# A change to a kernel

A Trainium2 kernel in raw Bass. Each change is traced through the code before it is run; then its result is given, and at the end why.

## The inputs

From the reference program:

~~~python
D_MODEL = 1024
BATCH = 1
SEQ = 256
DEPTH = 1
D_MIX = D_MODEL
D_POOL = D_MIX // 2
POOL_WINDOWS = (2, 4, 8, 16)
N_POOL_GROUPS = len(POOL_WINDOWS)
POOL_GROUP = D_POOL // N_POOL_GROUPS
D_ATTN = D_MIX - D_POOL
HEAD_DIM = 64
N_HEADS = D_ATTN // HEAD_DIM
DILATED_PATTERNS = ((128, 1), (512, 4), (2048, 16))
Q_BLOCK = 128
N_EXPERTS = 32
TOP_K = 4
D_EXPERT = D_MODEL
SWIGLU_LIMIT = 7.0
SWIGLU_ALPHA = 1.702
EPS = 1e-5
NEG_INF = -1e30
kernel_name = 'hybrid_pool_dilated_attn_moe'
_drawn_inputs = setup_inputs
def setup_inputs(seed: int = 0) -> dict:
    key = jax.random.key(seed)
    ks = jax.random.split(key, 14)
    f32 = jnp.float32
    d_in = D_POOL + 3 * D_ATTN
    nrm = lambda k, shape, scale: jax.random.normal(k, shape, f32) * scale
    return {
        'x': nrm(ks[0], (BATCH, SEQ, D_MODEL), 1.0),
        'g_mix': 1.0 + nrm(ks[1], (DEPTH, D_MODEL), 0.02),
        'w_in': nrm(ks[2], (DEPTH, D_MODEL, d_in), D_MODEL ** -0.5),
        'w_pool': nrm(ks[3], (DEPTH, N_POOL_GROUPS, POOL_GROUP, POOL_GROUP), POOL_GROUP ** -0.5),
        'pool_scale': 1.0 + nrm(ks[4], (DEPTH, D_POOL), 0.02),
        'w_out': nrm(ks[5], (DEPTH, D_MIX, D_MODEL), D_MIX ** -0.5),
        'g_ffn': 1.0 + nrm(ks[6], (DEPTH, D_MODEL), 0.02),
        'w_router': nrm(ks[7], (DEPTH, D_MODEL, N_EXPERTS), D_MODEL ** -0.5),
        'b_router': nrm(ks[8], (DEPTH, N_EXPERTS), 0.01),
        'w_gu': nrm(ks[9], (DEPTH, N_EXPERTS, D_MODEL, 2 * D_EXPERT), D_MODEL ** -0.5),
        'b_gu': nrm(ks[10], (DEPTH, N_EXPERTS, 2 * D_EXPERT), 0.01),
        'w_down': nrm(ks[11], (DEPTH, N_EXPERTS, D_EXPERT, D_MODEL), D_EXPERT ** -0.5),
        'b_down': nrm(ks[12], (DEPTH, N_EXPERTS, D_MODEL), 0.01),
        'g_final': 1.0 + nrm(ks[13], (D_MODEL,), 0.02),
    }
def setup_inputs(seed=0):
    import zlib
    import numpy as np
    out = dict(_drawn_inputs(seed))
    spreads = {}
    factors = {'b_gu': 8.0, 'b_down': 8.0, 'g_final': 2.745}
    for name, (base, spread) in spreads.items():
        noise = np.random.default_rng([zlib.crc32(name.encode()), seed]).standard_normal(out[name].shape)
        drawn = base * np.exp(spread * noise) if base else spread * noise
        out[name] = __import__('jax').numpy.asarray(drawn.astype(out[name].dtype))
    for name, factor in factors.items():
        out[name] = (out[name] * factor).astype(out[name].dtype)
    return out
~~~

## The kernel

This version passes the check below. Parts that the changes do not touch are left out, as marked.

~~~python
from contextlib import ExitStack
import concourse.bass as bass
import numpy as np
from concourse import mybir
F32 = mybir.dt.float32
F32R = mybir.dt.float32r
I32 = mybir.dt.int32
U32 = mybir.dt.uint32
ALU = mybir.AluOpType
ACT = mybir.ActivationFunctionType
AX = mybir.AxisListType
P = 128
T, D = 256, 1024
TT = T // P
DC = D // P
# ... lines 16 to 20 left out
E, K, FE = 32, 4, 1024
LIMIT, ALPHA, EPS = 7.0, 1.702, 1e-5
NEG = -1e30
SLOTS = 64
# ... lines 25 to 33 left out
PAIRS = E // 2
ROUND_TRIPLES = (6, 5, 5, 0)
MORE = sum(ROUND_TRIPLES)
_AT, _n = {}, 0
for _name, _w in (("ident", P), ("earlier", P), ("ones", P), ("slots", SLOTS), ("experts", E),
                  ("limits", 4), ("triples", 4), ("lncount0", P), ("lncount1", 2 * P), ("invcount", 4 * PAD),
                  ("fold", E)):
# ... lines 41 to 43 left out
def constants():
# ... lines 45 to 49 left out
    put("ident", np.eye(P))
    put("earlier", r[:, None] < r[None, :])
    put("ones", np.ones((P, P)))
    put("fold", np.tile(np.eye(E), (P // E, 1)))
    put("slots", np.tile(np.arange(SLOTS) + 1, (P, 1)))
    put("experts", np.tile(np.arange(E), (P, 1)))
    put("triples", np.tile(ROUND_TRIPLES, (P, 1)))
    put("limits", np.tile([SLOTS, 2 * SLOTS, 3 * SLOTS, T], (P, 1)))
    diff = np.arange(T)[:, None] - np.arange(T)[None, :]
# ... lines 59 to 64 left out
def hybrid_layer(nc, x, g_mix, w_in, w_pool, pool_scale, w_out, g_ffn, w_router, b_router,
                 w_gu, b_gu, w_down, b_down, g_final, consts, out):
    KB = 1024
    with ExitStack() as ctx:
# ... lines 69 to 73 left out
        def at(name, shape, dt, off):
            size = 4
            for s in shape[1:]:
                size *= s
            assert off + size <= arena_bytes, (name, off, size)
            return nc.alloc_sbuf_tensor_at(name, shape, dt, offset=base + off)
        W = PAD + T
# ... lines 81 to 84 left out
        xT = at("xT", [P, DC, 2, SLOTS], F32, 168 * KB)
        gu = at("gu", [P, FE], F32, 172 * KB)
# ... lines 87 to 97 left out
        disp = at("disp", [P, TT, 2, SLOTS], F32, 192 * KB + 256)
# ... lines 99 to 113 left out
        hTh = at("hTh", [P, DC, T], F32R, 168 * KB)
        hTl = at("hTl", [P, DC, T], F32R, 176 * KB)
# ... lines 116 to 119 left out
        mixh = [at("mixh0", [P, DC // 2, T], F32R, 168 * KB), at("mixh1", [P, DC // 2, T], F32R, 176 * KB)]
        mixl = [at("mixl0", [P, DC // 2, T], F32R, 172 * KB), at("mixl1", [P, DC // 2, T], F32R, 180 * KB)]
        pooled = at("pooled", [P, 4, T], F32, 64 * KB)
        wpool = at("wpool", [P, 4, P], F32, 68 * KB)
        wsA = at("wsA", [P, 4, W], F32, 70 * KB)
        wsB = at("wsB", [P, 3, W], F32, 70 * KB + 16 * W)
        sm1 = at("sm1", [P, H, 2 * P], F32, 77 * KB + 512)
        sm0 = at("sm0", [P, H, P], F32, 85 * KB + 512)
        uT = at("uT", [P, 4, W], F32, 184 * KB)
        qT = at("qT", [P, 4, T], F32, 188 * KB + 256)
# ... lines 130 to 136 stand in the diff
        weighted = at("weighted", [P, TT, K, E], F32, 183 * KB)
        top = [0]
        def small(name, shape, dt=F32):
            size = 4
            for s in shape[1:]:
                size *= s
            top[0] += (size + 31) // 32 * 32
            return at(name, shape, dt, top[0] - (size + 31) // 32 * 32)
        top[0] = 197 * KB + 4 * TT * H * (HD + 1)
        cst = small("cst", [P, N_CONST])
        wrt = small("wrt", [P, DC, E])
        rsb = small("rsb", [P, T])
        brt = small("brt", [P, E])
# ... lines 150 to 154 left out
        gT = small("gT", [P, DC])
# ... lines 156 to 160 left out
        top[0] = 197 * KB
        lg = small("lg", [P, TT, E])
# ... lines 163 to 169 left out
        mask = small("mask", [P, TT, E])
        comb = small("comb", [P, TT, E])
        ssqh = small("ssqh", [P, 2])
        rank = small("rank", [P, TT, E])
        most = small("most", [P, 1])
        over = small("over", [P, 4])
        nover = small("nover", [P, 1])
        further = small("further", [P, 1], I32)
        cpair = small("cpair", [P, TT, 2])
        rpair = small("rpair", [P, TT, 2])
        biasT = small("biasT", [P, 2 * DC, E])
        assert top[0] <= 197 * KB + 4 * TT * H * (HD + 1)
        ps = ctx.enter_context(nc.psum_tensor("ps", [P, 8, 512], F32))
# ... lines 183 to 188 stand in the diff
            return cst[0:rows, lo:hi]
        def bc(ap, *dims):
            return ap.broadcast_to(list(dims))
        x_loaded = [sem(f"x_loaded{b}") for b in range(DC // 2)]
        half_used = sem("half_used")
        halves_loaded = [sem(f"halves_loaded{r}") for r in range(2)]
        early_loaded, extra_loaded = sem("early_loaded"), sem("extra_loaded")
# ... lines 196 to 209 left out
        bgu_loaded, bdown_loaded = sem("bgu_loaded"), sem("bdown_loaded")
# ... lines 211 to 213 left out
        squares, inv_ready, rstd_ready, scaled = sem("squares"), sem("inv_ready"), sem("rstd_ready"), sem("scaled")
# ... lines 215 to 230 left out
        projected, h2_turned, h2T_act, h2T_dve, logits = (
            sem("projected"), sem("h2_turned"), sem("h2T_act"), sem("h2T_dve"), sem("logits"))
# ... lines 233 to 236 left out
        rounds_ready, combT_ready, comb2_zeroed = sem("rounds_ready"), sem("combT_ready"), sem("comb2_zeroed")
        bdown_zeroed = sem("bdown_zeroed")
        unit_used = sem("unit_used")
        biasT_ready, bias_added = sem("biasT_ready"), sem("bias_added")
# ... lines 241 to 243 left out
        first_disp, disp_ready, gated_ready, gathered, xT_ready = (
            sem("first_disp"), sem("disp_ready"), sem("gated_ready"), sem("gathered"), sem("xT_ready"))
# ... lines 246 to 263 left out
        def _(sp):
# ... lines 265 to 285 left out
            sp.dma_start(brt[:], b_router.broadcast_to([P, E])).then_inc(router_loaded, 16)
            sp.dma_start(gT[:].rearrange("p (k r) -> p k r", r=4),
# ... lines 288 to 293 left out
            def load_gu(e, u, s, half):
                dst = raw[:, s:s + 2].rearrange("p b r n -> p (b r n)")
                src = w_gu[0, bass.ds(e, 1), 4 * u * P:4 * (u + 1) * P, :].rearrange("a (p r) n -> p (a r n)", r=4)
                sp.dma_start(dst, src).then_inc(gu_loaded[half][u], 16)
            def load_gu_piece(e, k, s, loaded):
                src = w_gu[0, bass.ds(e, 1), 4 * (k // 2) * P:4 * (k // 2 + 1) * P, :].rearrange("a (p r) n -> p (a r) n", r=4)
                sp.dma_start(raw[:, s], src[:, 2 * (k % 2):2 * (k % 2) + 2, :]).then_inc(loaded[k], 16)
            def load_half(e, r, s):
                src = w_gu[0, bass.ds(e, 1), 0:4 * P, :].rearrange("a (p r) n -> p (a r) n", r=4)
                sp.dma_start(raw[:, s, r, :], src[:, r, :]).then_inc(halves_loaded[r], 16)
            def load_down(e, u, s, loaded):
                src = w_down[0, bass.ds(e, 1), :, :].rearrange("a (p r) n -> p (a r) n", r=8)
                sp.dma_start(raw[:, s].rearrange("p b (r n) -> p (b r) n", r=2),
                             src[:, 4 * u:4 * u + 4, :]).then_inc(loaded[u], 16)
            def load_pieces(e, u, s):
                src = w_down[0, bass.ds(e, 1), :, :].rearrange("a (p r) n -> p (a r) n", r=8)
                for v in range(2):
                    sp.dma_start(raw[:, s, v, :].rearrange("p (r n) -> p r n", r=2),
                                 src[:, 4 * u + 2 * v:4 * u + 2 * v + 2, :]).then_inc((halves_loaded, piece_loaded)[u][v], 16)
# ... lines 313 to 318 left out
                                   for u in range(2))
            sp.dma_start(raw[:, 1:3].rearrange("p b r n -> p (b r) n")[:, 1:4, :], low_rows[:, 1:4, :]).then_inc(
                gu_loaded[0][0], 16)
            sp.wait_ge(half_used, 2)
            load_down(0, 1, 0, down_loaded[0])
            sp.wait_ge(win_used, 1)
# ... lines 325 to 331 stand in the diff
            sp.dma_start(early[:, 0, :], low_rows[:, 0, :]).then_inc(early_loaded, 16)
            sp.dma_start(early[:, 1, :], high_rows[:, 2, :]).then_inc(early_loaded, 16)
            load_gu_piece(1, 3, 7, second_loaded)
            sp.wait_ge(half_projected, 2)
            load_down(0, 0, 8, down_loaded[0])
            sp.wait_ge(projected, 3)
            load_gu_piece(1, 2, 6, second_loaded)
# ... lines 339 to 346 stand in the diff
            def iteration(j, third, last=False, small=None, small_next=None):
                i = number(j, third)
                a = pair_of(i) * 2
                nxt = pair_of(i + 1) * 2
                def at_(k):
                    return buffer(j, third, k)
# ... lines 353 to 376 left out
                        free(i, k + u)
                        load_pieces(a + 1, u, at_(k + u))
                else:
                    for u in range(DN_U):
                        down(a + 1, u, k + u, down_loaded[1])
                if not last:
# ... lines 383 to 388 stand in the diff
            for third in range(3):
                iteration(0, third)
            with sp.Fori(1, triples) as j:
                for third in range(3):
                    iteration(j, third)
            iteration(triples, 0)
            iteration(triples, 1, small_next=last_loaded)
            iteration(triples, 2, last=True)
            sp.wait_ge(unit_used, number(triples, 2) * ITER_U + PRE_U)
# ... lines 398 to 400 left out
            for h in range(2):
                sp.wait_ge(out_ready[1 + h], 1)
                sp.dma_start(out[0, P:T, h * 512:(h + 1) * 512], outs[:, 1, h * 512:(h + 1) * 512]).then_inc(stored, 16)
            sp.wait_ge(stored, 16 * (TT + 1))
        @block.gpsimd
        def _(pool):
# ... lines 407 to 420 left out
            for g, w in enumerate(WINDOWS):
                ins = pool.tensor_tensor(pooled[:, g, 0:PAD], window_sums(g)[:, PAD:2 * PAD],
                                         c_("invcount")[:, g * PAD:(g + 1) * PAD], ALU.mult)
# ... lines 424 to 432 left out
        def _(act):
# ... lines 434 to 437 left out
            act.activation(scrap[:, 0:1], c_("ident")[:, 0:1], ACT.Sqrt)
# ... lines 439 to 441 left out
            def turned_high(b):
                act.wait_ge(x_turned, b + 1)
                for c in (2 * b, 2 * b + 1):
                    ins = act.activation(hTh[:, c, :], ps[:, b, (c % 2) * T:(c % 2 + 1) * T], ACT.Copy,
# ... lines 446 to 471 left out
            act.activation(scrap[:, 1:2], c_("ident")[:, 0:1], ACT.Exp)
# ... lines 473 to 503 left out
            for j in range(4):
                act.wait_ge(attended, j + 1)
                act.activation(mixh[1][:, j, :], ps[:, ATT[j], 0:T],
                               ACT.Copy).then_inc(ymix_ready, 1)
            act.wait_ge(ypool_done, 1)
            for g in range(4):
                ins = act.activation(mixh[0][:, g, :], ps[:, 4 + g // 2, (g % 2) * T:(g % 2 + 1) * T], ACT.Copy,
# ... lines 511 to 513 left out
            act.activation(scrap[:, 2:3], c_("ident")[:, 0:1], ACT.Sqrt)
            def root(t):
                act.wait_ge(inv_ready, t + 2)
                act.activation(rs[:, t:t + 1], inv[:, t:t + 1], ACT.Sqrt).then_inc(rstd_ready, 1)
                act.wait_ge(rstd_ready, t + 2)
            def scale_half(t, u):
                act.activation(h2[:, t, u * 512:(u + 1) * 512].rearrange("p (r q) -> p q r", r=4),
                               acc[:, t, u * 512:(u + 1) * 512].rearrange("p (q r) -> p q r", r=4), ACT.Copy,
                               scale=rs[:, t:t + 1]).then_inc(scaled, 1)
            def copy_turned(count, t, c, n, bank):
                act.wait_ge(h2_turned, count)
# ... lines 525 to 531 stand in the diff
            act.activation(junk2[1][:, 0:512], acc[:, 1, 0:512], ACT.Square, accum_out=ssqh[:, 0:1]).then_inc(squares, 1)
            root(0)
            scale_half(0, 0)
# ... lines 535 to 545 stand in the diff
            act.wait_ge(top_ready, 1)
            for t in range(TT):
                act.activation(e4[:, t, :], v8[:, t, 0:K], ACT.Exp, bias=nv1[:, t:t + 1],
                               accum_out=s4[:, t:t + 1]).then_inc(exp4_done, 1)
            act.activation(scrap[:, 4:5], c_("ident")[:, 0:1], ACT.Sigmoid)
            def gu_copy(e, half, used):
                act.wait_ge(unit_used, used)
# ... lines 553 to 566 left out
            act.wait_ge(rounds_ready, 1)
            last_pair = act.snap(act.value_load(further[0:1, 0:1], min_val=0, max_val=MORE) * 3 + (PAIRS - 1))
# ... lines 569 to 571 left out
            def iteration(i, last):
# ... lines 573 to 579 left out
                else:
                    act.activation(scrap[:, 5:6], c_("ones")[:, 0:1], ACT.Sqrt)
# ... lines 582 to 597 left out
        def _(dve):
# ... lines 599 to 610 left out
            def turned_low(b):
                dve.wait_ge(hTh_ready, b + 1)
                for c in (2 * b, 2 * b + 1):
                    ins = dve.scalar_tensor_tensor(
                        out=hTl[:, c, :], in0=ps[:, b, (c % 2) * T:(c % 2 + 1) * T], scalar=vecT[:, c:c + 1],
                        in1=hTh[:, c, :].bitcast(F32), op0=ALU.mult, op1=ALU.subtract)
# ... lines 617 to 631 left out
            link(dve.tensor_scalar(inv[:], ssq[:], 1.0 / D, EPS, ALU.mult, ALU.add))
# ... lines 633 to 636 left out
            dve.tensor_scalar(rsq[:], rs[:], HD ** -0.5, None, ALU.mult)
            for t in range(TT):
                ins = dve.tensor_scalar(diag[:, t, :], c_("ident"), rs[:, t:t + 1], None, ALU.mult)
            ins.then_inc(diag_ready, 1)
            for c in range(5):
                win_rest(1, c)
                if c == 2:
                    dve.wait_ge(rsb_turned, 1)
                    dve.tensor_copy(rsb[:], ps[:, 2, 0:T]).then_inc(rsb_ready, 1)
            def by_rstd(out_, bank):
                return dve.tensor_tensor(out_, ps[:, bank:bank + 2, :].rearrange("p a (b t) -> p (a b) t", b=2),
                                         bc(rsb[:].rearrange("p (a t) -> p a t", a=1), P, 4, T), ALU.mult)
# ... lines 649 to 657 left out
            def mask_and_max(n, sm, bank, lncount, keys):
                dve.wait_ge(scores, n + 1)
                dve.scalar_tensor_tensor(
                    out=sm[:], in0=ps[:, bank:bank + H * keys // 512, :].rearrange("p a (b k) -> p (a b) k", k=keys),
                    scalar=rsq[:, 1 - n:2 - n], in1=bc(c_(lncount).rearrange("p (a k) -> p a k", a=1), P, H, keys),
                    op0=ALU.mult, op1=ALU.add).then_inc(masked, 1)
                dve.wait_ge(masked, n + 1)
                link(dve.tensor_reduce(mxs[:, n, :], sm[:], AX.X, ALU.max))
                dve.tensor_scalar(nmx[:, n, :], mxs[:, n, :], -1.0, None, ALU.mult).then_inc(max_ready, 1)
            dve.wait_ge(const_loaded, 16)
            def normalise(tile, sm, keys):
                dve.wait_ge(exp_done, tile + 1)
                link(dve.reciprocal(rden[:, tile, :], den[:, tile, :]))
                dve.tensor_tensor(sm[:], sm[:], bc(rden[:, tile, :].rearrange("p (h a) -> p h a", a=1), P, H, keys),
                                  ALU.mult).then_inc(normalised, 1)
# ... lines 673 to 688 left out
            dve.tensor_scalar(vau[:, 0], ps[:, 2, :].rearrange("p (h d) -> p h d", h=H), rs[:, 0:1], None,
                              ALU.mult).then_inc(v_ready, 1)
            copy_probs(5)
            for j in range(4):
                dve.wait_ge(ymix_ready, j + 1)
                dve.tensor_tensor(mixl[1][:, j, :], ps[:, ATT[j], 0:T],
                                  mixh[1][:, j, :].bitcast(F32), ALU.subtract).then_inc(ymix_dve, 1)
            dve.wait_ge(windows_summed, 1)
            for g, w in enumerate(WINDOWS):
                ins = dve.scalar_tensor_tensor(out=pooled[:, g, PAD:T], in0=window_sums(g)[:, 2 * PAD:W], scalar=1.0 / w,
                                               in1=uT[:, g, 2 * PAD:W], op0=ALU.mult, op1=ALU.subtract)
# ... lines 700 to 702 left out
            for g in range(4):
                dve.wait_ge(ypool_high, g // 2 + 1)
                ins = dve.scalar_tensor_tensor(
                    out=mixl[0][:, g, :], in0=ps[:, 4 + g // 2, (g % 2) * T:(g % 2 + 1) * T],
                    scalar=vecT[:, DC + g:DC + g + 1],
                    in1=mixh[0][:, g, :].bitcast(F32), op0=ALU.mult, op1=ALU.subtract)
# ... lines 709 to 714 left out
            def copy_turned(count, t, c, n, bank):
                dve.wait_ge(h2_turned, count)
                dve.tensor_copy(h2T[:, c:c + n, t * P:(t + 1) * P],
                                ps[:, bank, 0:n * P].rearrange("p (c t) -> p c t", c=n)).then_inc(h2T_dve, 1)
            def inverse_tile(t, count):
                dve.wait_ge(squares, count + 1)
                link(dve.tensor_scalar(inv[:, t:t + 1], ssq[:, t:t + 1], 1.0 / D, EPS, ALU.mult, ALU.add))
                dve.reciprocal(inv[:, t:t + 1], inv[:, t:t + 1]).then_inc(inv_ready, 1)
            def top(t):
                dve.wait_ge(logits, t + 1)
                dve.wait_ge(rstd_ready, t + 2)
                link(dve.scalar_tensor_tensor(out=lg[:, t, :], in0=ps[:, t, 0:E], scalar=rs[:, t:t + 1],
                                              in1=brt[:], op0=ALU.mult, op1=ALU.add))
                link(dve.max(v8[:, t, :], lg[:, t, :]))
                link(dve.max_index(i8[:, t, :], v8[:, t, :], lg[:, t, :]))
                link(dve.tensor_tensor(onehot[:, t], bc(c_("experts").rearrange("p (a e) -> p a e", a=1), P, K, E),
                                       bc(i8[:, t, 0:K].rearrange("p (k a) -> p k a", a=1), P, K, E), ALU.is_equal))
                dve.tensor_reduce(mask[:, t, :], onehot[:, t].rearrange("p k e -> p e k"), AX.X,
                                  ALU.add).then_inc(mask_ready, 1)
            def first_slots(t, counts):
                dve.wait_ge(ranked, t + 1)
                dve.wait_ge(mask_ready, t + 1)
                link(dve.scalar_tensor_tensor(out=rank[:, t, :], in0=counts, scalar=1.0, in1=mask[:, t, :],
                                              op0=ALU.add, op1=ALU.mult))
                return dve.tensor_tensor(disp[:, t, :, :],
                                         bc(c_("slots").rearrange("p (a s) -> p a s", a=1), P, 2, SLOTS),
                                         bc(rank[:, t, 0:2].rearrange("p (a b) -> p a b", b=1), P, 2, SLOTS), ALU.is_equal)
            def gather_copy(job, count):
                dve.wait_ge(gathered, count)
                dve.tensor_tensor(xT[:, 4 * job:4 * job + 4].rearrange("p c e s -> p c (e s)"),
                                  ps[:, M[job], :].rearrange("p (c s) -> p c s", c=4),
                                  bc(gT[:, 4 * job:4 * job + 4].rearrange("p (c a) -> p c a", a=1), P, 4, P),
                                  ALU.mult).then_inc(xT_ready, 1)
            dve.wait_ge(router_loaded, 48)
# ... lines 749 to 759 stand in the diff
            inverse_tile(0, 2)
            dve.wait_ge(projected, 3)
            for q in range(2):
                cols = slice(512 + q * 256, 768 + q * 256)
                dve.tensor_tensor(acc[:, 1, cols], ps[:, 3, q * 256:(q + 1) * 256], acc[:, 1, cols], ALU.add).then_inc(
# ... lines 765 to 784 stand in the diff
                                          op0=ALU.is_lt, op1=ALU.mult))
            link(dve.tensor_reduce(nover[:], over[:], AX.X, ALU.add))
            dve.tensor_copy(further[:], nover[:]).then_inc(rounds_ready, 1)
            link(dve.tensor_tensor(weighted[:].rearrange("p t k e -> p (t k) e"),
                                   onehot[:].rearrange("p t k e -> p (t k) e"),
                                   bc(g4[:].rearrange("p t (k a) -> p (t k) a", a=1), P, TT * K, E), ALU.mult))
            link(dve.tensor_reduce(comb[:], weighted[:].rearrange("p t k e -> p t e k"), AX.X, ALU.add))
            dve.wait_ge(comb2_zeroed, 1)
            for h in range(2):
                ins = dve.tensor_copy(comb2[:, :, h * SLOTS:h * SLOTS + E], comb[:])
# ... lines 795 to 798 left out
            def build_gated(count):
                dve.wait_ge(pair_copied, count)
                for t in range(TT):
                    for a in range(2):
                        ins = dve.tensor_scalar(gated[:, t, a, :, :],
                                                bc(c_("slots").rearrange("p (a s) -> p a s", a=1), P, 2, SLOTS),
                                                rpair[:, t, a:a + 1], cpair[:, t, a:a + 1], ALU.is_equal, ALU.mult)
                ins.then_inc(gated_ready, 1)
            def build_disp(e):
                for t in range(TT):
                    mine = rank[:, t, bass.ds(e, 2)].rearrange("p (a b) -> p a b", b=1)
                    ins = dve.tensor_tensor(disp[:, t, :, :],
                                            bc(c_("slots").rearrange("p (a s) -> p a s", a=1), P, 2, SLOTS),
                                            bc(mine, P, 2, SLOTS), ALU.is_equal)
# ... lines 813 to 822 left out
            dve.wait_ge(rounds_ready, 1)
            last_pair = dve.snap(dve.value_load(further[0:1, 0:1], min_val=0, max_val=MORE) * 3 + (PAIRS - 1))
            dve.wait_ge(comb_turned, 1)
            dve.tensor_copy(combT[:], ps[:, 4, 0:T].rearrange("p (t q) -> p t q", t=TT)).then_inc(combT_ready, 1)
            turned = ps[:, M[0]:M[0] + 2, :].rearrange("p a (m s) -> p (a m) s", s=SLOTS)
            def clip(n, e):
                dve.wait_ge(gu_turned, n + 1)
                dve.tensor_tensor(biased[:].rearrange("p m x s -> p (m x) s"), turned,
                                  bc(biasT[:, :, bass.ds(e, 1)], P, 2 * DC, SLOTS), ALU.add).then_inc(bias_added, 1)
# ... lines 832 to 834 left out
            def swiglu(e, half):
                dve.wait_ge(sig_done, e + 1)
                dve.tensor_tensor(sig[:], gate[:], sig[:], ALU.mult).then_inc(gsig_done, 1)
                dve.wait_ge(gsig_done, e + 1)
                dve.scalar_tensor_tensor(out=actT[:, half], in0=lin[:], scalar=1.0, in1=sig[:], op0=ALU.add,
                                         op1=ALU.mult).then_inc(act_ready, 1)
            def add_scattered(i, job):
# ... lines 842 to 848 stand in the diff
                if not isinstance(i, int):
                    for job in range(4):
                        add_scattered(i, job)
                dve.wait_ge(disp_turned, i + 1)
                dve.tensor_copy(dispT[:].rearrange("p a t q -> p (a t q)"), ps[:, M[0], :]).then_inc(dispT_ready, 1)
                mine = 0 if isinstance(i, int) else dve.snap(pair_of(i) * 2)
                if not last:
                    dve.wait_ge(pair_taken, i + 1)
                    e = 2 if isinstance(i, int) else dve.snap(pair_of(i + 1) * 2)
                    build_disp(e)
# ... lines 859 to 866 stand in the diff
                    clip(i * 2 + 2, e)
            iteration(0, False)
            with dve.Fori(1, last_pair) as i:
                iteration(i, False)
            iteration(last_pair, True)
            dve.wait_ge(unit_used, (last_pair + 1) * ITER_U)
# ... lines 873 to 878 left out
            def weigh(t, h):
                cols = slice(h * 512, (h + 1) * 512)
                return dve.scalar_tensor_tensor(out=outs[:, t, cols], in0=acc[:, t, cols], scalar=rs[:, t:t + 1],
                                                in1=gfin[:, cols], op0=ALU.mult, op1=ALU.mult)
# ... lines 883 to 885 left out
            dve.tensor_tensor(outs[:, 0, 0:512], acc[:, 0, 0:512], gfin[:, 0:512], ALU.mult).then_inc(out_weighted, 1)
# ... lines 887 to 893 left out
        def _(pe):
            def mm(out_, lhsT, rhs, start=True, stop=True, shared=False):
                return pe.matmul(out_, lhsT, rhs, start=start, stop=stop, skip_group_check=shared)
            pe.wait_ge(ident_loaded, 16)
            def turn_x(b):
                pe.wait_ge(x_loaded[b], 16)
                for c in (2 * b, 2 * b + 1):
                    for t in range(TT):
                        ins = pe.transpose(ps[:, b, (c % 2) * T + t * P:(c % 2) * T + (t + 1) * P],
                                           acc[:, t, c * P:(c + 1) * P], c_("ident"))
                ins.then_inc(x_turned, 1)
            for _ in range(3):
                mm(ps[:, 4, 0:P], c_("ident"), c_("ident"))
            turn_x(0)
            pe.wait_ge(vec_loaded, 48)
            pe.transpose(ps[:, 7, 0:2 * DC + 4], vecs[:], c_("ident", 2 * DC + 4)[:, 0:2 * DC + 4]).then_inc(vec_turned, 1)
            def by_channel(c, bank, h, column):
                last = c == DC - 1
                for j in range(4):
                    o = ps[:, bank + j // 2, (j % 2) * T:(j % 2 + 1) * T]
                    cols = slice(column + j * P, column + (j + 1) * P)
                    first = c == 0
                    mm(o, winh[h][c][:, cols], hTh[:, c, :], start=first and j % 2 == 0, stop=False, shared=True)
                    mm(o, winh[h][c][:, cols], hTl[:, c, :], start=False, stop=False, shared=True)
                    ins = mm(o, winl[h][c][:, cols], hTh[:, c, :], start=False, stop=last, shared=True)
                return ins
            def first_chunk(parts):
                for product, (w, x_) in enumerate(((winh, hTh), (winh, hTl), (winl, hTh))):
                    if product == 1:
                        pe.wait_ge(hTl_ready, 1)
                    for n, (bank, column) in enumerate(parts):
                        if product != 1:
                            pe.wait_ge((win_low if product else win_high)[0], n + 1)
                        for j in range(4):
                            mm(ps[:, bank + j // 2, (j % 2) * T:(j % 2 + 1) * T],
                               w[0][0][:, column + j * P:column + (j + 1) * P], x_[:, 0, :],
                               start=product == 0 and j % 2 == 0, stop=False, shared=True)
            def by_token(c, h, column):
                first, last = c == 0, c == DC - 1
                for t in range(TT):
                    o, cols, tok = ps[:, 2 + t, :], slice(column, column + DA), slice(t * P, (t + 1) * P)
                    mm(o, hTh[:, c, tok], winh[h][c][:, cols], start=first, stop=False)
                    mm(o, hTh[:, c, tok], winl[h][c][:, cols], start=False, stop=False)
                    ins = mm(o, hTl[:, c, tok], winh[h][c][:, cols], start=False, stop=last)
                return ins
            for _ in range(5):
                mm(ps[:, 5, 0:P], c_("ident"), c_("ident"))
# ... lines 941 to 944 left out
            for c in range(1, DC):
# ... lines 946 to 951 left out
                if c == 6:
                    pe.wait_ge(const_loaded, 16)
                    pe.wait_ge(diag_ready, 1)
                    for t in range(TT):
                        ins = mm(ps[:, 2, t * P:(t + 1) * P], c_("ones"), diag[:, t, :])
# ... lines 957 to 959 left out
            def score(n, bank, keys):
                tile = 1 - n
                for h in range(H):
# ... lines 963 to 965 left out
                    ins = mm(ps[:, bank + s // per, (s % per) * keys:(s % per + 1) * keys],
# ... lines 967 to 981 left out
            def project(t, n, chunks):
                tok, cols, o = slice(t * P, (t + 1) * P), slice(n * 512, (n + 1) * 512), ps[:, 2 * t + n, :]
                for c in chunks:
                    high, low = mixh[c // 4][:, c % 4, tok], mixl[c // 4][:, c % 4, tok]
                    mm(o, high, wouth[c][:, cols], start=c == 4, stop=False)
                    mm(o, high, woutl[c][:, cols], start=False, stop=False)
                    ins = mm(o, low, wouth[c][:, cols], start=False, stop=c == 3)
                return ins
            def turn_probs(n):
                for j in range(4):
                    src = sm0[:, 4 * (n - 4) + j, :] if n >= 4 else sm1[:, 2 * n + j // 2, (j % 2) * P:(j % 2 + 1) * P]
                    ins = pe.transpose(ps[:, 4 + n % 4, j * P:(j + 1) * P], src, c_("ident"))
# ... lines 994 to 1015 left out
            def attend(j, kb):
                for a in range(2):
                    rows, s = slice(a * HD, (a + 1) * HD), 4 * a + j
                    ins = mm(ps[rows, ATT[j], kb * P:T], vau[:, kb, 2 * j + a, :],
                             prT[s // 4][:, s % 4, 2 * kb:2 + kb, :].rearrange("p b q -> p (b q)"),
                             start=kb == 1, stop=kb == 0, shared=True)
# ... lines 1022 to 1035 left out
            for c in range(4, DC):
                pe.wait_ge(ymix_dve, c - 3)
                if c == 6:
# ... lines 1039 to 1042 left out
                    for g in range(4):
                        ins = mm(ps[:, 4 + g // 2, (g % 2) * T:(g % 2 + 1) * T], wpool[:, g, :], pooled[:, g, :])
# ... lines 1045 to 1060 left out
            def turn_chunks(t, chunks, bank):
                for n, c in enumerate(chunks):
                    ins = pe.transpose(ps[:, bank, n * P:(n + 1) * P], acc[:, t, c * P:(c + 1) * P], c_("ident"))
                return ins
            def route(t, chunks):
                for c in chunks:
                    ins = mm(ps[c % 4 * E:(c % 4 + 1) * E, 1 + t, 0:P], wrt[:, c, :], h2T[:, c, t * P:(t + 1) * P],
                             start=c < 4, stop=c >= 4, shared=True)
                return ins
            def fold(t):
                pe.wait_ge(parts_ready, t + 1)
# ... lines 1072 to 1080 stand in the diff
            turn_chunks(0, range(4, DC), 5).then_inc(h2_turned, 1)
            project(1, 1, range(2, 4)).then_inc(projected, 1)
            pe.wait_ge(wrt_scaled, 1)
            pe.wait_ge(h2T_act, 1)
            pe.wait_ge(h2T_dve, 1)
# ... lines 1086 to 1107 stand in the diff
            pe.wait_ge(scaled, 2)
            first_gather(0, range(4, 6))
            pe.wait_ge(mask_ready, 2)
            mm(ps[:, 3, 0:E], c_("earlier"), mask[:, 1, :], start=False, shared=True).then_inc(ranked, 1)
            first_gather(0, range(6, DC))
            mm(ps[:, 5, 0:E], c_("ones"), mask[:, 0, :], stop=False)
# ... lines 1114 to 1122 stand in the diff
                        ins = mm(ps[:, M[job], (c % 4) * P:(c % 4 + 1) * P],
                                 h2[:, t, c * P:(c + 1) * P],
                                 disp[:, t, :, :], start=t == 0, stop=t == TT - 1)
                ins.then_inc(gathered, 1)
            def gu_unit(half, c, s, count, pieces=None, place=None):
                r = c % 2
                if pieces is third_loaded and c < 2:
# ... lines 1130 to 1135 left out
                for b in range(2):
                    for h in range(2):
                        col = h * FE + b * 512
                        weights = (raw[:, s, r, :] if place is None else place)[:, col:col + 512]
                        ins = mm(ps[h * SLOTS:(h + 1) * SLOTS, GU[half] + b, :], xT[:, c, half, :],
# ... lines 1141 to 1144 left out
            def down_unit(half, u, s, count, last=False):
                if not last:
                    pe.wait_ge(down_loaded[half][u], count * 16)
                for r in range(4):
# ... lines 1149 to 1151 left out
                    for h in range(2):
                        col = r % 2 * D + h * 512
                        ins = mm(ps[h * SLOTS:(h + 1) * SLOTS, Y[half], :], actT[:, half, m, :],
                                 raw[:, s, r // 2, col:col + 512], start=m == 0, stop=m == DC - 1)
                ins.then_inc(unit_used, 1)
            def turn_gu(e):
                pe.wait_ge(gu_copied, e + 1)
                for m in range(DC):
                    ins = pe.transpose(ps[:, M[m // 4], (m % 4) * P:(m % 4 + 1) * P],
                                       gu[:, m * P:(m + 1) * P], c_("ident"))
                ins.then_inc(gu_turned, 1)
            def scatter(t, biases):
                for h in range(2):
                    rows = slice(h * SLOTS, (h + 1) * SLOTS)
                    if biases:
                        mm(ps[:, M[h], :], combT[rows, t, :], bdown[rows, :], stop=False)
                    for a in range(2):
                        ins = mm(ps[:, M[h], :], dispT[rows, a, t, :], ysc[rows, a, :],
# ... lines 1170 to 1176 stand in the diff
                    pe.wait_ge(extra_loaded, 16)
                gu_unit(0, c, 1 + c // 2, 1, place=early[:, 0, :] if c == 0 else early[:, 1, :] if c == 6
                        else extra[:, :] if c == DC - 1 else None)
            for c in range(2):
                gu_unit(1, c, buffer(None, 0, 0), 0, second_loaded)
            pe.wait_ge(comb_ready, 1)
            for t in range(TT):
                ins = pe.transpose(ps[:, 4, t * P:(t + 1) * P], comb2[:, t, :], c_("ident"))
# ... lines 1185 to 1191 stand in the diff
                for k in range(DC):
                    if not (first and k < 2):
                        gu_unit(1, k, buffer(j, third, k // 2), i - 1, pieces)
                    if k == (2 if first else 1):
                        pe.wait_ge(gate_clipped, i * 2 + 1)
                        pe.wait_ge(up_clipped, i * 2 + 1)
                    if k == 1 and not first:
# ... lines 1199 to 1206 left out
                    if k == 3:
# ... lines 1208 to 1210 left out
                        for a in range(2):
                            for t in range(TT):
                                ins = pe.transpose(ps[:, M[0], (2 * a + t) * P:(2 * a + t + 1) * P],
                                                   gated[:, t, a, :, :].rearrange("p c s -> p (c s)"), c_("ident"))
                        ins.then_inc(disp_turned, 1)
                pe.wait_ge(act_ready, i * 2 + 1)
                down_unit(0, 0, buffer(j, third, 4), i + 1)
                if not last:
                    pe.wait_ge(disp_ready, i + 2)
                    pe.wait_ge(dispT_ready, i + 1)
                    gather(0)
                    if not first:
# ... lines 1223 to 1229 stand in the diff
                    pe.wait_ge(added, i * 4 - 4 + (TT + 4))
                    turn_gu(i * 2 + 1)
                    down_unit(0, 1, buffer(j, third, 5), i + 1)
                gap = GU_U if last else 0
                if not last:
                    for k in range(DC):
                        gu_unit(0, k, buffer(j, third, 6 + k // 2), i + 1, third_loaded if first else None)
# ... lines 1237 to 1249 left out
            def last_scatter(a, t):
                for h in range(2):
                    rows = slice(h * SLOTS, (h + 1) * SLOTS)
                    ins = mm(ps[:, 2 * t + h, :], dispT[rows, a, t, :], ysc[rows, a, :], start=a == 0, stop=a == 1)
# ... lines 1254 to 1259 left out
            with pe.Fori(1, triples) as j:
                for third in range(3):
                    iteration(j, third, False)
            iteration(triples, 0, False, biases=True)
            iteration(triples, 1, False)
            iteration(triples, 2, True, pieces=last_loaded)
            pe.wait_ge(outputs_ready, triples * 6 + 9)
            last_scatter(1, 0)
            last_scatter(1, 1)
_INS = ["x", "g_mix", "w_in", "w_pool", "pool_scale", "w_out", "g_ffn", "w_router", "b_router",
        "w_gu", "b_gu", "w_down", "b_down", "g_final"]
def kernel(**inputs):
# ... lines 1272 to 1279 left out
    args.append(nc.dram_tensor("out", (1, T, D), F32, kind="ExternalOutput").ap())
# ... lines 1281 to 1283 left out
~~~

## The check

Each version is built for the chip and then run in the instruction-level simulator with its race detector on. The run must end, and the outputs must be finite and agree with the reference within bounds. A version can fail by a data race, a semaphore race, a deadlock, NaN or inf, wrong values, a read of memory that it has not written, or a refusal by the build. The simulator fills memory that was never written with NaN and refuses most reads of bytes that still belong to an earlier tile.

## Change 1, to the kernel above

~~~diff
--- before.py
+++ after.py
@@ -130,7 +130,7 @@
         kT = at("kT", [P, 4, T], F32, 192 * KB + 256)
         vau = at("vau", [P, TT, H, HD], F32, 197 * KB)
         prT = [at("prT0", [P, H // 2, 3, P], F32, 188 * KB + 256), at("prT1", [P, H // 2, 3, P], F32, 89 * KB + 512)]
-        bgu = at("bgu", [E, 2 * FE], F32, 188 * KB + 256)
+        bgu = at("bgu", [P, 2, FE // 4], F32, 188 * KB + 256)
         junk2 = [at(f"junk2{t}", [P, D], F32, (192 * KB + 256, 188 * KB)[t]) for t in range(TT)]
         h2T = at("h2T", [P, DC, T], F32, 176 * KB)
         onehot = at("onehot", [P, TT, K, E], F32, 195 * KB + 256)
@@ -183,6 +183,7 @@
         GU = (0, 2)
         Y = (4, 5)
         M = (6, 7)
+        FIRST_M = (6, 4, 7, 7)
         ATT = (6, 7, 4, 5)
         def c_(name, rows=P):
             lo, hi = _AT[name]
@@ -325,7 +326,9 @@
             sp.dma_start(raw[:, 3], high_rows[:, 0:2, :]).then_inc(gu_loaded[0][1], 16)
             sp.wait_ge(attended, 4)
             load_gu_piece(1, 1, 5, second_loaded)
-            sp.dma_start(bgu[:], b_gu[0]).then_inc(bgu_loaded, 16)
+            for g in range(4):
+                src = b_gu[0].rearrange("e (h g n) -> g e h n", h=2, g=4)
+                sp.dma_start(bgu[32 * g:32 * (g + 1)], src[g]).then_inc(bgu_loaded, 16)
             sp.wait_ge(ypool_done, 1)
             load_gu_piece(1, 0, 4, second_loaded)
             sp.wait_ge(half_projected, 1)
@@ -339,8 +342,6 @@
             sp.wait_ge(logits, 2)
             sp.dma_start(extra[:], high_rows[:, 3, :]).then_inc(extra_loaded, 16)
             load_half(2, 0, buffer(None, 0, GU_U + DN_U))
-            sp.wait_ge(rounds_ready, 1)
-            triples = sp.snap(sp.value_load(further[0:1, 0:1], min_val=0, max_val=MORE) + 4)
             def free(i, k):
                 before = PRE_U + k - RAW
                 sp.wait_ge(unit_used, i * ITER_U + (before if isinstance(i, int) and i == 0 and before < 4 else before + 1))
@@ -383,6 +384,8 @@
                     gate_up(nxt + 1, ITER_U, 1, small_next)
                     down(nxt, 0, ITER_U + GU_U, down_loaded[0])
             iteration(None, 0, small=third_loaded, small_next=fourth_loaded)
+            sp.wait_ge(rounds_ready, 1)
+            triples = sp.snap(sp.value_load(further[0:1, 0:1], min_val=0, max_val=MORE) + 4)
             sp.wait_ge(bdown_zeroed, 1)
             for h in range(2):
                 sp.dma_start(bdown[h * SLOTS:h * SLOTS + E, :], b_down[0, :, h * 512:(h + 1) * 512]).then_inc(bdown_loaded, 16)
@@ -525,7 +528,7 @@
                 act.activation(h2T[:, c:c + n, t * P:(t + 1) * P], ps[:, bank, 0:n * P].rearrange("p (c t) -> p c t", c=n),
                                ACT.Copy).then_inc(h2T_act, 1)
             act.wait_ge(added, 1)
-            act.wait_ge(biasT_ready, 4)
+            act.wait_ge(biasT_ready, 1)
             act.activation(junk2[0][:], acc[:, 0, :], ACT.Square, accum_out=ssq[:, 0:1]).then_inc(squares, 1)
             copy_turned(1, 0, 0, 4, 4)
             act.wait_ge(half_added, 1)
@@ -535,11 +538,12 @@
             act.wait_ge(added, 2)
             act.activation(junk2[1][:, 512:D], acc[:, 1, 512:D], ACT.Square, accum_out=ssqh[:, 1:2]).then_inc(squares, 1)
             copy_turned(3, 1, 0, 4, 6)
+            copy_turned(4, 1, 4, 4, 7)
             act.wait_ge(routed, 2)
             act.wait_ge(logits, 1)
             act.activation(parts[:], ps[:, 2, 0:P], ACT.Copy).then_inc(parts_ready, 1)
+            root(1)
             scale_half(0, 1)
-            root(1)
             scale_half(1, 0)
             scale_half(1, 1)
             act.activation(scrap[:, 3:4], c_("ones")[:, 0:1], ACT.Exp)
@@ -749,11 +753,9 @@
             for c in range(DC):
                 ins = dve.tensor_scalar(wrt[:, c, :], wrt[:, c, :], vecT[:, DC + 4 + c:DC + 5 + c], None, ALU.mult)
             ins.then_inc(wrt_scaled, 1)
-            dve.wait_ge(bgu_loaded, 16)
-            for g in range(4):
-                src = bgu[:].rearrange("e (h g q r) -> e g r h q", h=2, g=4, r=8)
-                ins = dve.transpose(biasT[32 * g:32 * (g + 1)].rearrange("p (r h) e -> p r h e", h=2), src[:, g])
-                ins.then_inc(biasT_ready, 1)
+            dve.wait_ge(bgu_loaded, 64)
+            dve.transpose(biasT[:].rearrange("p (r h) e -> p r h e", h=2),
+                          bgu[:].rearrange("p h (q r) -> p r h q", r=8)).then_inc(biasT_ready, 1)
             add_mixer(0, 0, 2, 1).then_inc(added, 1)
             add_mixer(1, 0, 1, 2).then_inc(half_added, 1)
             copy_turned(2, 0, 4, 4, 5)
@@ -765,20 +767,24 @@
                     added if q else half_added, 1)
             dve.wait_ge(routed, 1)
             dve.tensor_copy(parts[:], ps[:, 1, 0:P]).then_inc(parts_ready, 1)
-            copy_turned(4, 1, 4, 4, 7)
+            top(0)
             dve.wait_ge(squares, 5)
             link(dve.tensor_tensor(ssq[:, 1:2], ssqh[:, 0:1], ssqh[:, 1:2], ALU.add))
             inverse_tile(1, 4)
-            top(0)
             first_slots(0, ps[:, 5, 0:E]).then_inc(first_disp, 1)
             top(1)
             dve.tensor_scalar(nv1[:], v8[:, :, 0], -1.0, None, ALU.mult).then_inc(top_ready, 1)
             first_slots(1, ps[:, 3, 0:E]).then_inc(disp_ready, 1)
+            for n in range(2):
+                dve.wait_ge(gathered, n + 1)
+                dve.tensor_tensor(xT[:, 2 * n:2 * n + 2].rearrange("p c e s -> p c (e s)"),
+                                  ps[:, FIRST_M[n], n * T:(n + 1) * T].rearrange("p (c s) -> p c s", c=2),
+                                  bc(gT[:, 2 * n:2 * n + 2].rearrange("p (c a) -> p c a", a=1), P, 2, P),
+                                  ALU.mult).then_inc(xT_ready, 1)
+            gather_copy(1, 3)
             dve.wait_ge(exp4_done, 2)
             link(dve.reciprocal(r4[:], s4[:]))
             link(dve.tensor_tensor(g4[:], e4[:], bc(r4[:].rearrange("p (t a) -> p t a", a=1), P, TT, K), ALU.mult))
-            gather_copy(0, 1)
-            gather_copy(1, 2)
             dve.wait_ge(ranked, 3)
             link(dve.tensor_reduce(most[:], ps[:, 5, 0:E], AX.X, ALU.max))
             link(dve.scalar_tensor_tensor(out=over[:], in0=c_("limits"), scalar=most[:, 0:1], in1=c_("triples"),
@@ -842,7 +848,7 @@
                 dve.wait_ge(scattered, i * 4 - 4 + (job + 1))
                 part = acc[:, job // 2, (job % 2) * 512:(job % 2 + 1) * 512]
                 dve.tensor_tensor(part, ps[:, M[job % 2], :], part, ALU.add).then_inc(added, 1)
-            dve.wait_ge(biasT_ready, 4)
+            dve.wait_ge(biasT_ready, 1)
             clip(0, 0)
             def iteration(i, last):
                 swiglu(i * 2, 0)
@@ -859,8 +865,8 @@
                     pair_ranks(e)
                     build_gated(i + 2)
                     next_round(e, i + 2)
-                    gather_copy(0, i * 2 + 3)
-                    gather_copy(1, i * 2 + 4)
+                    gather_copy(0, i * 2 + 4)
+                    gather_copy(1, i * 2 + 5)
                 clip(i * 2 + 1, mine + 1)
                 swiglu(i * 2 + 1, 1)
                 if not last:
@@ -1072,9 +1078,9 @@
                 mm(ps[:, t, 0:E], parts[:, :], c_("fold")).then_inc(logits, 1)
             def first_gather(t, chunks):
                 for c in chunks:
-                    ins = mm(ps[:, M[c // 4], (c % 4) * P:(c % 4 + 1) * P],
+                    ins = mm(ps[:, FIRST_M[c // 2], (c % 4) * P:(c % 4 + 1) * P],
                              h2[:, t, c * P:(c + 1) * P],
-                             disp[:, t, :, :], start=t == 0 and c % 4 == 0, stop=t == TT - 1, shared=True)
+                             disp[:, t, :, :], start=t == 0 and c in (0, 2, 4), stop=t == TT - 1, shared=True)
                 return ins
             pe.wait_ge(added, 1)
             turn_chunks(0, range(4), 4).then_inc(h2_turned, 1)
@@ -1086,22 +1092,18 @@
             route(0, range(DC)).then_inc(routed, 1)
             pe.wait_ge(half_added, 1)
             turn_chunks(1, range(4), 6).then_inc(h2_turned, 1)
+            fold(0)
             pe.wait_ge(added, 2)
             turn_chunks(1, range(4, DC), 7).then_inc(h2_turned, 1)
-            fold(0)
-            for _ in range(4):
-                mm(ps[:, 3, P:2 * P], c_("ident"), c_("ident"))
-            pe.wait_ge(h2T_act, 2)
-            pe.wait_ge(h2T_dve, 2)
+            for _ in range(3):
+                mm(ps[:, 4, 0:P], c_("ident"), c_("ident"))
+            pe.wait_ge(h2T_act, 3)
             route(1, range(DC)).then_inc(routed, 1)
-            for _ in range(4):
-                mm(ps[:, 3, P:2 * P], c_("ident"), c_("ident"))
-            fold(1)
-            for _ in range(4):
-                mm(ps[:, 3, P:2 * P], c_("ident"), c_("ident"))
             pe.wait_ge(mask_ready, 1)
             mm(ps[:, 5, 0:E], c_("earlier"), mask[:, 0, :]).then_inc(ranked, 1)
             mm(ps[:, 3, 0:E], c_("ones"), mask[:, 0, :], stop=False, shared=True)
+            fold(1)
+            mm(ps[:, 4, 0:P], c_("ident"), c_("ident"))
             pe.wait_ge(first_disp, 1)
             pe.wait_ge(scaled, 1)
             first_gather(0, range(4))
@@ -1114,9 +1116,8 @@
             mm(ps[:, 5, 0:E], c_("ones"), mask[:, 1, :], start=False).then_inc(ranked, 1)
             pe.wait_ge(disp_ready, 1)
             pe.wait_ge(scaled, 3)
-            first_gather(1, range(4)).then_inc(gathered, 1)
-            pe.wait_ge(scaled, 4)
-            first_gather(1, range(4, DC)).then_inc(gathered, 1)
+            first_gather(1, range(2)).then_inc(gathered, 1)
+            first_gather(1, range(2, 4)).then_inc(gathered, 1)
             def gather(job):
                 for c in range(4 * job, 4 * job + 4):
                     for t in range(TT):
@@ -1170,7 +1171,10 @@
                                  start=a == 0 and not biases, stop=a == 1)
                     ins.then_inc(scattered, 1)
             for c in range(DC):
-                pe.wait_ge(xT_ready, c // 4 + 1)
+                if c == 2:
+                    pe.wait_ge(scaled, 4)
+                    first_gather(1, range(4, DC)).then_inc(gathered, 1)
+                pe.wait_ge(xT_ready, min(c // 2, 2) + 1)
                 if c == 0:
                     pe.wait_ge(early_loaded, 32)
                 if c == DC - 1:
@@ -1185,7 +1189,7 @@
             ins.then_inc(comb_turned, 1)
             pe.wait_ge(rounds_ready, 1)
             turn_gu(0)
-            pe.wait_ge(biasT_ready, 4)
+            pe.wait_ge(biasT_ready, 1)
             triples = pe.snap(pe.value_load(further[0:1, 0:1], min_val=0, max_val=MORE) + 4)
             def iteration(j, third, last, first=False, biases=False, pieces=None):
                 i = number(j, third)
@@ -1223,7 +1227,7 @@
                         pe.wait_ge(added, i * 4 - 4 + (TT + 4))
                     gather(1)
                     down_unit(0, 1, buffer(j, third, 5), i + 1)
-                    pe.wait_ge(xT_ready, i * 2 + 4)
+                    pe.wait_ge(xT_ready, i * 2 + 5)
                     turn_gu(i * 2 + 1)
                 else:
                     pe.wait_ge(dispT_ready, i + 1)
~~~

### Trace

1. The diff, in order.
- `bgu` goes from [32, 2048] to [128, 2, 256] at 188 KB+256.
- `FIRST_M = (6, 4, 7, 7)` is added.
- SP issues four `bgu` DMAs on `bgu_loaded` and takes the `rounds_ready` wait and `triples` load after `iteration(None, 0, ...)`.
- ACT waits `biasT_ready` 1, takes over `copy_turned(4, 1, 4, 4, 7)`, and runs `root(1)` before `scale_half(0, 1)`.
- DVE does one transpose, calls `top(0)` earlier, and copies the first gather in three pieces. Later `gather_copy` counts rise by one.
- PE moves both folds and the warm-up matmuls (to bank 4), splits the first gather over banks 6, 4 and 7, defers the t=1 part of chunks 4 to 7 into the gate-up loop, and waits `xT_ready` at `i * 2 + 5`.

2. Bias load. `b_gu[0]` is [32, 2048] = h2 · g4 · n256, so `src[g]` is [32, 2, 256], the same as `bgu[32*g:32*(g+1)]`. Four DMAs give 64, and DVE waits 64. That is the full total, so no partial count of a DMA can meet it. All 128 partitions are written before the read.

3. Does the single transpose compute the same table? Input partition 32g+e, free (r, h, q), element n = 8q+r. The Trainium skill's VectorE page says the DVE transpose works on independent 32×32 blocks, so each block stays in partition group g and output partition 32g+q holds (r, h, e). The old code wrote exactly `biasT[32g+q, (r h), e]`. Both patterns have the old number of dimensions.

4. Bytes of `bgu`: 2048 per partition, 188K+256 to 190K+256, now on partitions 32 to 127 too. `uT` ends at 184K+4·272·4 = 188K+256 if PAD is 16 and only abuts. `qT` and `prT0` overlap; `sp.wait_ge(attended, 4)` stands before the DMAs. `junk2[1]` overlaps, and ACT writes it after `act.wait_ge(biasT_ready, 1)`. Some tensor placements are left out and are not judged.

5. `biasT_ready` rises once; the three printed waits all say 1. No wait for 4 remains in printed lines.

6. Second transpose copy. ACT now increments `h2T_act` for counts 1, 3 and 4, total 3, and PE waits 3 before `route(1)`. DVE increments `h2T_dve` once, and PE waits 1. The removed DVE copy stood after `projected` 3; could ACT overwrite `mixl1` (180K to 184K) too early? ACT waits `h2_turned` 4, which PE raises after `project(1, 1, ...)`, and matmuls complete in program order, so those reads are over.

7. Router chain for deadlock.
- `fold(0)` needs `parts_ready` 1, from DVE after `routed` 1 and `projected` 3, both already issued by PE.
- `top(0)` needs `logits` 1 and `rstd_ready` 2 (`root(0)`). It raises `mask_ready` 1.
- DVE then does `inverse_tile(1, 4)` on `squares` 5, which lets ACT's `root(1)` pass `inv_ready` 3.
- ACT's part copy needs `routed` 2 and `logits` 1; neither depends on `root(1)`.
- PE waits `mask_ready` 1, raises `ranked` 1, then `fold(1)` waits `parts_ready` 2.
- `first_slots(0)` needs `ranked` 1. `top(1)` needs `logits` 2 and `rstd_ready` 3.
No cycle appears.

8. Does early `top(0)` touch live bytes? `onehot` (195K+256 to 196K+256) and `disp` lie in `junk2[0]`. ACT's square into it ends before `squares` 3, which `inverse_tile(0, 2)` waits for. `rs[:, 0]` read against `rs[:, 1]` written are different columns.

9. Banks before the gather. `fold(0)` writes bank 0 after `added` 1. `fold(1)` writes bank 1 after DVE's part copy, shown by `parts_ready`. Bank 3 keeps `ones·mask0` with start; the bank-3 warm-ups are gone, and `earlier·mask1` accumulates with nothing clearing between. Bank 5 is overwritten only after `first_disp`. The warm-ups in bank 4 follow ACT's copy of it, closed by `pe.wait_ge(h2T_act, 1)`.

10. Gather bits. Chunks 0, 1 use bank 6 columns 0:256, start at c=0. Chunks 2, 3 use bank 4 columns 256:512, start at c=2. Chunks 4 to 7 fill bank 7, start at c=4. Per the skill's PSUM page, start clears a whole bank's bits in the written quadrants. The last bank-4 warm-up is before c=2, and no other start in 4, 6 or 7 comes between t=0 and t=1; `gu_unit(0, 0)` and `(0, 1)` write banks 0 and 1. Banks 6 and 7 were emptied by ACT, closed by `h2T_act` 3.

11. DVE copies: n=0 reads bank 6 columns 0:256 into `xT[:, 0:2]`; n=1 reads bank 4 columns 256:512 into `xT[:, 2:4]`; `gather_copy(1, 3)` reads bank 7 into `xT[:, 4:8]`. These match. While DVE reads bank 6, PE writes 4; while DVE reads 4, PE writes 0, 1 or 7. No bank is shared.

12. PE waits `xT_ready` 1, 1, 2, 2, 3, 3, 3, 3 for c = 0 to 7. At c=2 it waits `scaled` 4 and raises `gathered` 3 before its own `xT_ready` 2 wait. DVE blocks on `gathered` 3, which needs PE to finish units 0 and 1. Those use `early` and slot 1, loaded before SP's `logits` wait. DVE has already supplied `xT_ready` 1, so this closes.

13. Are banks 0 and 1 free for the gate-up units? `disp_ready` 1 follows both `top` reads and the bank-3 read. Bank 4 is rewritten by the comb transposes after `xT_ready` 3; `turn_gu(0)` reuses bank 7 after it too.

14. Steady counts. The start gives `gathered` = `xT_ready` = 3. For i=0 the gathers raise 4 and 5; DVE waits `i*2+4` and `i*2+5`, and PE waits `xT_ready` 5. For i=1: 6 and 7, wait 7. Last gathering round i=L-1: 2L+3 both sides. Consistent.

15. SP move. Did `rounds_ready` shield a slot? Slot numbers in the printed lines (1 to 3 first, `buffer(None, 0, 0)` as 4) fit nine slots. Reloads wait on `unit_used`; the first reused slot waits for at least 1, so PE has finished reading it. Row 0 of slot 1 was already loaded before the old wait. Parts of `iteration` are left out. SP's other waits keep their order, so the delayed `triples` adds no dependency; it is assigned before `Fori`.

16. The deferred t=1 gather reads `disp` and `h2` later. DVE cannot rebuild `disp` before its own `gathered` 3 wait.

17. No fault found. The riskiest new access is the gather in banks 4 and 7 across interleaved work; `min(c // 2, 2) + 1` with the single start per bank closes it. The forecast is that the version should pass, with residual risk in the unprinted placements.

Verdict before the run: it passes the check (chance of passing: 86 in 100).

### Result

The version passed the check. It also gave the right result on a Trainium2 chip.

## Why change 1 passed

A near version failed with a data race:

~~~text
PsumBankConflict: PSUM bank conflict (core 0): DVE READ(ps) and the earlier PE WRITE(ps) both use PSUM bank 6, partitions 0-31, and nothing orders them: the earlier instruction is PE instruction #574 and engine DVE is only synchronized with PE instructions through #572.
Prior Instruction I-2259 :  PE Matmult out=[dt.float32@ps_set+3456:[[4096, 128], [1, 128]]] in=[dt.float32@disp_66_set+128:[[256, 128], [1, 128]], dt.float32@h2_65_set+1408:[[2048, 128], [1, 128]]] start_tensor_calc=False stop_tensor_calc=True tile_size=(128, 128) tile_position=(0, 0)  update:S[gathered]++1
[cut]
~~~

From that version to this one:

~~~diff
--- before.py
+++ after.py
@@ -184,4 +184,5 @@
         Y = (4, 5)
         M = (6, 7)
+        FIRST_M = (6, 4, 7, 7)
         ATT = (6, 7, 4, 5)
         def c_(name, rows=P):
@@ -778,5 +779,5 @@
                 dve.wait_ge(gathered, n + 1)
                 dve.tensor_tensor(xT[:, 2 * n:2 * n + 2].rearrange("p c e s -> p c (e s)"),
-                                  ps[:, M[0], n * T:(n + 1) * T].rearrange("p (c s) -> p c s", c=2),
+                                  ps[:, FIRST_M[n], n * T:(n + 1) * T].rearrange("p (c s) -> p c s", c=2),
                                   bc(gT[:, 2 * n:2 * n + 2].rearrange("p (c a) -> p c a", a=1), P, 2, P),
                                   ALU.mult).then_inc(xT_ready, 1)
@@ -1078,7 +1079,7 @@
             def first_gather(t, chunks):
                 for c in chunks:
-                    ins = mm(ps[:, M[c // 4], (c % 4) * P:(c % 4 + 1) * P],
+                    ins = mm(ps[:, FIRST_M[c // 2], (c % 4) * P:(c % 4 + 1) * P],
                              h2[:, t, c * P:(c + 1) * P],
-                             disp[:, t, :, :], start=t == 0 and c % 4 == 0, stop=t == TT - 1, shared=True)
+                             disp[:, t, :, :], start=t == 0 and c in (0, 2, 4), stop=t == TT - 1, shared=True)
                 return ins
             pe.wait_ge(added, 1)
~~~

The riskiest place is the first gather's split hand-off. PE issues `first_gather(1, range(2)).then_inc(gathered, 1)` and, with no wait between, `first_gather(1, range(2, 4)).then_inc(gathered, 1)`. DVE starts reading at `gathered` 1, so the second pair's matmuls may run during that read.

`FIRST_M = (6, 4, 7, 7)` keeps it safe. Chunks 0 and 1 are in bank 6, chunks 2 and 3 in bank 4, and `FIRST_M[n]` makes DVE read the same banks. Since bank 4 now has its own accumulation, `c in (0, 2, 4)` gives each bank one start.

The near version used `M[c // 4]` and `M[0]`, so both pairs shared bank 6. Its message names PE #574, output offset 3456 = 6·512 + 384, which is chunk 3's columns; `h2` offset 1408 = 1024 + 384 confirms t=1, c=3. This is the matmul that raises `gathered` for the second pair. DVE was synchronized only through #572, likely t=1, c=1, and its read is likely the n=0 copy.

The columns differ, but the bank does not. The message states the bank rule, and the PSUM page says disjoint columns of one bank × quadrant still collide on the chip. The near version on a chip: not run.

The trace in hindsight. The forecast was right. Step 11 decided it: DVE reads bank 6 while PE writes bank 4, then reads bank 4 while PE writes 0, 1 or 7. Step 10 rightly closes the starts.

Step 17 is false in "`min(c // 2, 2) + 1` with the single start per bank closes it". Both of the first two t=1 pairs are issued before the first `xT_ready` wait, so that wait cannot order chunk 2 and 3 writes against DVE's first read. `FIRST_M` does.

Step 15 rests on left-out values of `RAW`, `PRE_U` and the body of `iteration` for "nine slots" and "at least 1". Step 4 left some placements open, and step 16 does not name who next writes over `h2`. The pass settles these for the simulator's check; the chip gave the right result too.

To carry over. When a PSUM result is handed over in pieces so that a reader starts early, check that the matmuls issued after the first increment go to another bank × quadrant than the one being read, or wait for the reader, and that each new bank × quadrant whose accumulation groups are open at once has its own single start; disjoint columns are not enough.
